# A change to a kernel

A Trainium2 kernel in raw Bass. Each change is traced through the code before it is run; then its result is given, and at the end why.

## The inputs

From the reference program:

~~~python
D_MODEL = 1024
BATCH = 1
SEQ = 512
DEPTH = 1
GRID_W = 64
CTX_LEN = 256
MLA_HEADS = 8
QK_NOPE = 64
QK_ROPE = 32
QK_DIM = QK_NOPE + QK_ROPE
V_DIM = 64
Q_LORA = 384
KV_LORA = 256
ROPE_THETA = 10000.0
Q_BLOCK = 128
F_GROUPS = 4
F_GROUP_DIM = 128
D_F = F_GROUPS * F_GROUP_DIM
OFF_Q = 0
OFF_KV = OFF_Q + Q_LORA
OFF_KPE = OFF_KV + KV_LORA
OFF_F = OFF_KPE + QK_ROPE
OFF_GA = OFF_F + D_F
OFF_GB = OFF_GA + D_MODEL
N_IN = OFF_GB + D_MODEL
N_EXPERTS = 16
D_EXPERT = 512
CAPACITY_FACTOR = 2
EPS = 1e-6
LRU_HEADS = 16
LRU_HEAD_DIM = 64
D_LRU = LRU_HEADS * LRU_HEAD_DIM
SC_GROUPS = 8
SC_GROUP_DIM = 64
D_SC = SC_GROUPS * SC_GROUP_DIM
D_MIX = D_LRU + D_SC
D_IN = 2 * D_LRU + 3 * D_SC
LRU_CONV_WIDTH = 4
SC_CONV_WIDTH = 3
RG_C = 8.0
D_FF = 3 * D_MODEL
FFN_CONV_WIDTH = 3
_drawn_inputs = setup_inputs
def setup_inputs(seed=0):
    out = dict(first_inputs(seed))
    for name, value in second_inputs(seed + 1).items():
        if name != "x":
            out[name + "_2"] = value
    return out
def setup_inputs(seed=0):
    import zlib
    import numpy as np
    out = dict(_drawn_inputs(seed))
    spreads = {}
    factors = {'ctx': 5.746,
     'c_ctx': 4.001,
     'b_mod': 3.425,
     'norm1_g': 8.0,
     'q_a_norm_g': 8.0,
     'kv_a_norm_g': 8.0,
     'w_q_up': 3.367,
     'q_norm_g': 8.0,
     'k_norm_g': 8.0,
     'norm2_g': 7.982,
     'norm1_g_2': 3.651,
     'lru_ba_2': 64.0,
     'lru_bx_2': 64.0,
     'norm2_g_2': 22.408,
     'final_g_2': 7.484,
     'lru_conv_b_2': 8.0}
    for name, (base, spread) in spreads.items():
        noise = np.random.default_rng([zlib.crc32(name.encode()), seed]).standard_normal(out[name].shape)
        drawn = base * np.exp(spread * noise) if base else spread * noise
        out[name] = __import__('jax').numpy.asarray(drawn.astype(out[name].dtype))
    for name, factor in factors.items():
        out[name] = (out[name] * factor).astype(out[name].dtype)
    return out
~~~

## The kernel

This version passes the check below. Parts that the changes do not touch are left out, as marked.

~~~python
import concourse.bass as bass
from concourse import mybir
from contextlib import ExitStack
F32 = mybir.dt.float32
F32R = mybir.dt.float32r
I32 = mybir.dt.int32
U32 = mybir.dt.uint32
ALU = mybir.AluOpType
ACT = mybir.ActivationFunctionType
AX = mybir.AxisListType
P = 128
T = 512
TC = 256
TK = T + TC
D = 1024
KD = D // P
EPS = 1e-6
H = 8
QK = 96
NOPE = 64
ROPE = 32
VD = 64
QL = 384 // P
KL = 256 // P
# ... lines 25 to 37 left out
CH = 2048
NRAW = 4
NHL = 3
NEX = 15
EX_CHUNKS = 12
SECTIONS = [("s1", 19, True), ("mod_b", 16, False), ("wo", 2, True), ("w_out", 4, True),
            ("w_in_2", 14, True), ("w_out_2", 6, True), ("ffn", 36, True)]
B = 128
S1_QKV, S1_KPE, S1_F, S1_DFT = 0, 44 * B, 46 * B, 80 * B
# ... lines 47 to 60 left out
COLS = {}
# ... lines 62 to 66 left out
    COLS[_name] = _n
    _n += _w
NCOLS = _n
class Order:
    def __init__(self):
        self.at = {}
    def add(self, *name):
        assert name not in self.at, name
        self.at[name] = len(self.at)
# ... lines 76 to 79 left out
class Plan:
# ... lines 81 to 107 left out
    def freed_count(self, t):
        return self.freed[t][1]
# ... lines 110 to 135 left out
SPLIT0 = {s: section_start(s, True) for s, _, sp in SECTIONS if sp}
# ... lines 137 to 206 left out
def make_plan():
    p = Plan()
    s1 = SPLIT0["s1"]
# ... lines 210 to 360 left out
    for j in range(KD):
        p.add("mix_o", j, by=("resid_done", RES2 + j + 1), split=blocks(SPLIT0["w_out_2"], j * 12 * B, 12),
              bank=(5, 2, 0, 3, 1, 4, 1, 4)[j])
    w = SPLIT0["ffn"]
# ... lines 365 to 372 left out
PLAN = make_plan()
TILE = PLAN.tiles
LAST = PLAN.last_user
NSPLIT = len(RAW_OF_SPLIT)
def split_due(c):
    due = [LAST["split", c - NHL] + 1] if c >= NHL else [(TILE["rows", 0], TILE["rows", 1], TILE["rows", 1] + 1)[c]]
    if c >= SPLIT0["w_in_2"]:
# ... lines 380 to 384 left out
    if SPLIT0["wo"] <= c < SPLIT0["w_in_2"]:
        due.append(TILE["sT", min(1 + 2 * (c - SPLIT0["wo"]), H - 1), 5])
# ... lines 387 to 391 left out
def build(nc, stream, cols_d, x_d, ctx_d, router_d, wab_d, rope_d, rope_t_d, rot_d, dftc_d, ident_d, iota_d, xt_d, out):
    with ExitStack() as ctx:
        base = 16512
        def at(name, kb, shape, dt=F32):
            return nc.alloc_sbuf_tensor_at(name, shape, dt, offset=base + int(kb * 1024))
        def sem(name):
            return ctx.enter_context(nc.semaphore(name))
        raw = at("raw", 0, [P, NRAW, CH])
        w_hi = at("w_hi", 32, [P, NHL, CH], F32R)
        w_lo = at("w_lo", 56, [P, NHL, CH], F32R)
        ex_ring = at("ex_ring", 0, [P, NEX - 1, CH])
        R = 80
        x1 = at("x1", R + 96, [P, KD, T])
        cols = at("cols", R + 122.75, [P, NCOLS])
# ... lines 406 to 412 left out
        def part(off, n):
            return small[:, off:off + n]
        a1, a1c, a2 = part(0, 8), part(8, 8), part(16, 8)
        eps, csil = part(24, 1), part(32, 16)
        nc8, c8 = part(64, 8), part(72, 8)
        sp_z, sp_s, sp_s2, sp_p = part(80, 8), part(88, 8), part(96, 8), part(104, 8)
        mx2, mxq, gcol = part(112, 8), part(120, 4), part(128, 8)
        ny, rcol, kpe_s = part(136, 10), part(146, 10), part(156, KT)
        shift_r = part(168, NE)
        h_hi = at("h_hi", R + 0, [P, KD, T], F32R)
        h_lo = at("h_lo", R + 16, [P, KD, T], F32R)
        hc_hi = at("hc_hi", R + 32, [P, KD, TC], F32R)
        hc_lo = at("hc_lo", R + 40, [P, KD, TC], F32R)
        x0 = at("x0", R + 48, [P, KD, T])
        c0 = at("c0", R + 64, [P, KD, TC])
        sq_x0 = at("sq_x0", R + 72, [P, KD, T])
        sq_c0 = at("sq_c0", R + 88, [P, KD, TC])
        pre = at("pre", R + 96, [P, 2, T])
        mod_in = [at(f"mod_in{i}", R + kb, [P, KD, 2 * P]) for i, kb in enumerate((0, 16, 8, 24, 32, 40, 72, 80))]
        sum_x = at("sum_x", R + 106, [P, T])
        sum_c = at("sum_c", R + 100, [P, TC])
# ... lines 434 to 436 left out
        ckvg = at("ckvg", R + 54, [P, KL, TK])
        sq_q = at("sq_cq", R + 60, [P, QL, T])
        sq_kv = at("sq_ckv", R + 66, [P, KL, TK])
        cq_hi = at("cq_hi", R + 80, [P, QL, T], F32R)
        cq_lo = at("cq_lo", R + 86, [P, QL, T], F32R)
        ckv_hi = at("ckv_hi", R + 92, [P, KL, TK], F32R)
        ckv_lo = at("ckv_lo", R + 98, [P, KL, TK], F32R)
        f_hi = at("f_hi", R + 32, [P, NF, T], F32R)
        f_lo = at("f_lo", R + 40, [P, NF, T], F32R)
        fc_hi = at("fc_hi", R + 48, [P, 2, 2, 2, 256], F32R)
        fc_lo = at("fc_lo", R + 56, [P, 2, 2, 2, 256], F32R)
        ga = at("ga", R + 48, [P, KD, T])
        gbf = at("gbf", R + 64, [P, KD, T])
# ... lines 450 to 455 stand in the diff
        dftc = at("dftc", R + 119, [P, 256])
        dftc_hi = at("dftc_hi", R + 120, [P, 256], F32R)
        dftc_lo = at("dftc_lo", R + 121, [P, 256], F32R)
        rotm = at("rotm", R + 122, [QK, QK])
        macc = at("macc", R + 104, [P, 4, 2, B])
# ... lines 461 to 468 left out
        k_tok = [at(f"k_tok{t}", R + kb, [P, H, QK]) for t, kb in enumerate((104, 107, 110, 28, 12, 15))]
# ... lines 470 to 475 left out
        k_hi = [at("k_hi0", R + 22, [QK + 1, TK], F32R), at("k_hi1", R + 86, [QK + 1, TK], F32R)]
        k_lo = [at("k_lo0", R + 25, [QK + 1, TK], F32R), at("k_lo1", R + 89, [QK + 1, TK], F32R)]
        probs = [at(f"probs{k}", R + kb, [P, T]) for k, kb in enumerate((92, 94, 96, 32, 42, 44))]
# ... lines 479 to 501 left out
        ex_last = at("ex_last", R + 64, [P, CH])
# ... lines 503 to 551 left out
        first_pre = psum[:, PLAN.bank[TILE["rows", 0]], :]
# ... lines 553 to 558 left out
        w_lo_done = sem("w_lo_done")
# ... lines 560 to 562 left out
        tile_full = sem("tile_full")
        freed_act = sem("freed_act")
        freed_dve = sem("freed_dve")
        hi_done = sem("hi_done")
        lo_done = sem("lo_done")
        cols_in = sem("cols_in")
        consts_in = sem("consts_in")
        ident_in = sem("ident_in")
        cpad_zero = sem("cpad_zero")
# ... lines 572 to 577 stand in the diff
        x_again = sem("x_again")
        wab_in = sem("wab_in")
        silu_done = sem("silu_done")
        sq_done = sem("sq_done")
        sq_added = sem("sq_added")
        group_summed = sem("group_summed")
# ... lines 584 to 586 left out
        act_seq = sem("act_seq")
# ... lines 588 to 642 left out
        freeing = {"act": freed_act, "dve": freed_dve, "lo_done": lo_done, "resid_done": resid_done,
                   "four_done": four_done, "ids_done": ids_done, "kr_done": kr_done, "qtok_done": qtok_done, "ktok_done": ktok_done, "logit_max": logit_max, "rows_copied": rows_copied, "act_done": act_done, "conv_done": conv_done,
                   "pre_done": pre_done, "accg_done": accg_done, "accu_done": accu_done,
                   "modb_done": modb_done, "silu_e": silu_e, "act_t_done": act_t_done,
                   "rcol_done": rcol_done, "lru_b_done": lru_b_done}
        block = ctx.enter_context(nc.Block())
        def col(name, j=0, n=1):
# ... lines 650 to 655 stand in the diff
        def _(sp):
            sp.dma_start(cols[:], cols_d).then_inc(cols_in, 16)
            def load(n, slot):
                sp.dma_start(raw[:, slot, :], stream[n, :, :]).then_inc(raw_full[slot], 16)
            for i in range(4):
                sp.dma_start(x0[:, 2 * i:2 * i + 2, :], x_d[:, 2 * i:2 * i + 2, :]).then_inc(x_in[i], 16)
# ... lines 662 to 681 left out
            sp.dma_start(rope_cs[NOPE:QK, :, :], rope_d).then_inc(consts_in, 16)
            sp.dma_start(rope_t[:], rope_t_d).then_inc(consts_in, 16)
            def refill(n):
                split, k = CHUNKS[n - NRAW]
                if split:
                    sp.wait_ge(w_lo_done, k + 1)
# ... lines 688 to 694 left out
            for i, m in enumerate(EX_FIRST[:-1]):
                if i < NRAW:
                    sp.wait_ge(w_lo_done, CHUNKS[RING_EX - NRAW + i][1] + 1)
                elif i < NRAW + 2 * NHL:
                    sp.wait_ge(tile_full, LAST["split", LAST_SPLIT - NHL + (i - NRAW) // 2] + 1)
# ... lines 700 to 702 left out
            for t, half in X_TOK:
                w = slice(half * T, half * T + T)
                sp.wait_ge(freed_act, PLAN.freed_count(TILE["x_tok", t, half]))
# ... lines 706 to 721 left out
            for n, (half, t) in enumerate(Y_TILES):
# ... lines 723 to 730 left out
        def _(pool):
            nc.gpsimd.memset(cpad[:], 0.0).then_inc(cpad_zero, 1)
            nc.gpsimd.memset(ones[:], 1.0).then_inc(ones_done, 1)
            for s in range(2):
# ... lines 735 to 738 left out
                w = slice(s * CH // 2, (s + 1) * CH // 2)
                nc.gpsimd.tensor_tensor(w_lo[:, 0, w], raw[:, 0, w], w_hi[:, 0, w].bitcast(F32), ALU.subtract)\
                    .then_inc(w_lo_first if s == 0 else w_lo_done, 1)
            def lo(c, slot, raw_slot):
                pool.wait_ge(w_hi_done, c + 1)
                if LAST_SPLIT <= c < LAST_SPLIT + NHL:
                    pool.wait_ge(ex_used, last_in(4 + NHL + slot) + 1)
                if c == LAST_SPLIT + 1:
# ... lines 747 to 751 left out
                    nc.gpsimd.tensor_tensor(w_lo[:, slot, w], raw[:, raw_slot, w], w_hi[:, slot, w].bitcast(F32),
                                            ALU.subtract).then_inc(w_lo_done, 1)
                    return
                nc.gpsimd.tensor_tensor(w_lo[:, slot, :], raw[:, raw_slot, :], w_hi[:, slot, :].bitcast(F32),
                                        ALU.subtract).then_inc(w_lo_done, 1)
# ... lines 757 to 765 left out
            def add_probs(h):
# ... lines 767 to 769 left out
                for k in range(1, KT if h < H - 1 else KT - 1):
                    pool.wait_ge(freed_act, PLAN.freed_count(TILE["sT", h, k]))
# ... lines 772 to 783 left out
        def _(pe):
            mm = nc.tensor.matmul
            seen = [0]
            def open_tile(*name):
                t = TILE[name]
                prev = PLAN.prev[t]
                if prev is not None:
                    pe.wait_ge(freeing[PLAN.freed[prev][0]], PLAN.freed_count(prev))
                return psum[:, PLAN.bank[t], :]
            def weights(base, off, width):
# ... lines 794 to 802 left out
                elif c + 1 > seen[0]:
                    pe.wait_ge(w_lo_done, c + 1)
# ... lines 805 to 810 left out
            def done(ins):
                ins.then_inc(tile_full, 1)
            def project(o, base, off, width, ks, x_of):
                for i, k in enumerate(ks):
                    last = mm3(o, weights(base, off + i * width, width), x_of(k), i == 0, i == len(ks) - 1)
                return last
# ... lines 817 to 824 left out
            def mod_tile(g):
                o = open_tile("mod", g)
                pe.wait_ge(freed_act, PLAN.freed_count(TILE["rows", g]))
                for b in range(4):
                    last = mm(o[:, 2 * b:2 * b + 2], mod_rows[:, g % 2, b * P:(b + 1) * P], col("sel", 0, 2),
                              start=True, stop=True)
                done(last)
            def mod_b_tile(k):
                o = open_tile("mod_b", k)
                pe.wait_ge(macc_done, k + 1)
                for m in range(2):
                    last = mm(o[:, m:m + 1], macc[:, k % 4, m, :], one, start=True, stop=True)
# ... lines 837 to 839 left out
            def idle_products(n, bank):
                for _ in range(n):
                    mm(psum[:, bank, 0:P], ones[:], ones[:], start=True, stop=True)
            def columns(o, at, src, tiles, rows=P, start=True, stop=True):
                for t in range(tiles):
                    last = mm(o[:, at + t:at + t + 1], src[:, t * P:(t + 1) * P], one[0:rows, :],
                              start=start and t == 0, stop=stop, skip_group_check=True)
                return last
            def broadcast(o, at, tiles, rows=P):
                for t in range(tiles):
                    last = mm(o[0:rows, t * P:(t + 1) * P], rcol[:, at + t:at + t + 1].to_broadcast([P, rows]), ident[:],
# ... lines 851 to 856 left out
            def row_sums(o, src, j):
                return mm(o[32 * (j % 4):32 * (j % 4) + 32, :], ones[:, 0:32], src[:, j, :], start=j < 4, stop=j >= 4)
            def sum_columns(name, rows_name, src, tiles):
                o = open_tile(name)
                pe.wait_ge(freed_act, PLAN.freed_count(TILE[rows_name]))
                for t in range(tiles):
                    last = mm(o[:, t:t + 1], src[:, t * P:(t + 1) * P], col("sel"), start=True, stop=True)
# ... lines 864 to 866 left out
            for j in range(KD):
                pe.wait_ge(sq_done, j // 2 + 1)
# ... lines 869 to 880 left out
            s1 = SPLIT0["s1"]
            hx = lambda k: (h_hi[:, k, :], h_lo[:, k, :])
            hcx = lambda k: (hc_hi[:, k, :], hc_lo[:, k, :])
# ... lines 884 to 892 left out
            ks = range(KD)
            first = [open_tile("cq", j) for j in range(QL)] + [open_tile("ckv", j) for j in range(KL)]
            def qkv_step(i, k):
                pe.wait_ge(lo_done, SPLITS["h", k] + 1)
                block = cq_block(i, k) if i < QL else ckv_first_block(i - QL, k)
                return mm3(first[i], weights(s1, block, B), hx(k), k == 0, k == KD - 1)
            for k in range(KD):
                for i in range(QL + KL):
# ... lines 901 to 907 left out
                    if k == 5 and i == 2:
                        o = open_tile("ssqc_rows")
                        pe.wait_ge(sq_done, 5)
                        for j in range(KD):
                            last = row_sums(o[:, 0:TC], sq_c0, j)
                        done(last)
                    if k == 6 and i == 0:
                        sum_columns("ssq_cc", "ssqc_rows", sum_c, TC // P)
                    if k == 6 and i == QL + KL - 1:
                        o = open_tile("bc_c")
# ... lines 918 to 925 stand in the diff
                for k in ks:
                    pe.wait_ge(lo_done, SPLITS["hc", k] + 1)
                    last = mm3(o[:, j * TC:(j + 1) * TC], weights(s1, ckv_block(j, k), B), hcx(k), k == 0, k == KD - 1)
            done(last)
            rope_rows(1)
            pe.wait_ge(consts_in, 16 * 6)
            def fourier_in(g):
                done(project(open_tile("f", g), s1, S1_F + g * 8 * B, B, ks, hx))
# ... lines 934 to 937 left out
            columns(o, TT, sq_kv[:, 0, :], KT, start=False)
            pe.wait_ge(act_seq, 3)
            for t in range(KT):
                last = mm(o[:, TT + KT + t:TT + KT + t + 1], sqk[NOPE:QK, t * P:(t + 1) * P], one[NOPE:QK, :],
                          start=False, stop=True, skip_group_check=True)
            done(last)
            fourier_in(1)
            o3 = open_tile("bc_cq"), open_tile("bc_ckv", 0), open_tile("bc_ckv", 1)
            wait_rcol()
            done(broadcast(o3[0], 0, TT))
# ... lines 948 to 954 stand in the diff
            for g in range(NF + 1):
                if g < NF:
                    pe.wait_ge(lo_done, SPLITS["f", g] + 1)
                    for half in range(2):
                        o = open_tile("f_ch", g, half)
                        for t in range(2):
# ... lines 961 to 964 left out
                if g == 1:
                    o = open_tile("kr")
                    pe.wait_ge(freed_dve, PLAN.freed_count(TILE["rot_k"]))
                    for t in range(KT):
                        last = nc.tensor.transpose(o[:, t * ROPE:(t + 1) * ROPE], kraw[NOPE:QK, t * P:(t + 1) * P],
                                                   ident[NOPE:QK, NOPE:QK])
                    done(last)
                if g >= 1:
                    pe.wait_ge(lo_done, SPLITS["f_ch", g - 1, 1] + 1)
                    for name, part, first, n in (("four_s", 1, FH, FH), ("four", 0, 0, FH + 2)):
                        o = open_tile(name, g - 1)
                        a = slice(part * P, part * P + P)
                        for t in range(TT):
                            x_hi, x_lo = weights(s1, S1_DFT + t * T, T)
                            last = mm3(o[:, 0:n], (fc_hi[:, (g - 1) % 2, t // 2, t % 2, a], fc_lo[:, (g - 1) % 2, t // 2, t % 2, a]),
                                       (x_hi[:, first:first + n], x_lo[:, first:first + n]), t == 0, t == TT - 1)
                        done(last)
            for half in range(2):
                for t in range(TT):
                    o = open_tile("uq", half, t)
                    tok = slice(t * P, t * P + P)
                    for k in range(QL):
                        last = mm3(o[:, 0:QW], (cq_hi[:, k, tok], cq_lo[:, k, tok]), weights(s1, q_block(half, k), QW),
                                   k == 0, k == QL - 1)
                    done(last)
            for j in range(KD):
                done(project(open_tile("ga", j), s1, S1_GA + j * 8 * B, B, ks, hx))
                if j >= 4:
                    mod_b_tile(j - 4)
            for j in range(KD):
                done(project(open_tile("gb", j), s1, S1_GB + j * 8 * B, B, ks, hx))
                mod_b_tile(4 + j)
            pe.wait_ge(lo_done, SPLITS["four", NF - 1] + 1)
            def four_out(j, behind=None):
                o = open_tile("four_o", j)
                for k in range(NF):
                    last = mm3(o, weights(s1, S1_FO[j] + k * B, B), (f_hi[:, k, :], f_lo[:, k, :]), k == 0, k == NF - 1)
# ... lines 1002 to 1008 left out
            def token_rows(o, t, off):
                tok = slice(t * P, t * P + P)
                for k in range(KL):
                    last = mm3(o, (ckv_hi[:, k, tok], ckv_lo[:, k, tok]), weights(s1, off + k * T, T),
                               k == 0, k == KL - 1)
# ... lines 1014 to 1018 left out
            def head_t(h):
# ... lines 1020 to 1024 left out
                for s in range(2):
                    o = open_tile("kT", h, s)
                    for i, t in enumerate(range(0, TT) if s == 0 else range(TT, KT)):
# ... lines 1028 to 1030 left out
            KH = TK // 2
            def max_tile(h, q, s):
# ... lines 1033 to 1035 left out
                done(mm(o[:, 0:KH], q_hi[b][0:QK, q * P:(q + 1) * P], k_hi[b][0:QK, s * KH:(s + 1) * KH],
# ... lines 1037 to 1058 left out
            def pv_pair(h, k):
                if k == 0 and h >= 2:
                    pe.wait_ge(o_sum, h - 1)
                pe.wait_ge(freed_act, PLAN.freed_count(TILE["sT", h, k + 1]))
# ... lines 1063 to 1077 left out
            for h in range(H):
                b = h % 2
                for k in range(KT):
                    o = open_tile("sT", h, k)
                    if k == 0:
                        pe.wait_ge(lo_done, SPLITS["k", h, 1] + 1)
                        pe.wait_ge(freed_act, PLAN.freed_count(TILE["mx_row", h]))
# ... lines 1085 to 1110 left out
            def last_columns(norm, buf, slots):
                pe.wait_ge(sq_done, SQ0 + (norm + 1) * KD)
                columns(psum[:, 7, :], 0, buf[:, (KD - 2) % slots, :], TT, start=False).then_inc(cols_done, 1)
            def group_squares(b):
                for i in range(4):
                    pe.wait_ge(sq_done, SQ0 + KD + 4 * b + i + 1)
# ... lines 1117 to 1171 left out
            pe.wait_ge(freed_act, PLAN.freed_count(TILE["x_tok", TT - 1, 1]))
# ... lines 1173 to 1175 left out
            pe.wait_ge(freed_dve, PLAN.freed_count(TILE["work_t"]))
# ... lines 1177 to 1234 left out
            for i in range(PAIRS):
# ... lines 1236 to 1244 left out
                for c in range(4):
                    if c % 2 == 0:
                        pe.wait_ge(freed_act, PLAN.freed_count(TILE["xe", i, c // 2]))
# ... lines 1248 to 1332 left out
            def bank_free(q, t):
                t -= 5
                if t < 0 and isinstance(q, int) and q == 0:
                    prev = PLAN.prev[FFN0 + t + 5]
                    pe.wait_ge(freeing[PLAN.freed[prev][0]], PLAN.freed_count(prev))
# ... lines 1338 to 1343 left out
            def quarter(q, behind=lambda t: None):
                got = [0]
                def ww(off):
                    c, o = off // CH, off % CH
                    if c + 1 > got[0]:
                        pe.wait_ge(w_lo_done, q * FFN_CHUNKS + ffc + c + 1)
# ... lines 1350 to 1392 left out
            def token_tile(n):
# ... lines 1394 to 1403 left out
                for k in range(4):
                    last = mm(o[:, k * P:(k + 1) * P], x1[:, half * 4 + k, t * P:(t + 1) * P], diag_g[:, half * 4 + k, :],
# ... lines 1406 to 1414 left out
        def _(act):
            A = nc.scalar.activation
            nsplit = [0]
            def split_weights(t):
                while 0 < nsplit[0] < NSPLIT and SPLIT_DUE[nsplit[0]] <= t:
# ... lines 1420 to 1424 left out
                    if LAST_SPLIT <= c < LAST_SPLIT + NHL:
                        act.wait_ge(ex_used, last_in(4 + c % NHL) + 1)
                    A(w_hi[:, c % NHL, :], raw[:, n % NRAW, :], ACT.Copy).then_inc(w_hi_done, 1)
                    nsplit[0] += 1
            def take(*name):
                split_weights(TILE[name])
                full(act, *name)
                return bank(*name)
            def hi(dst, src, **kw):
                A(dst, src, ACT.Identity if "bias" in kw else ACT.Copy, **kw).then_inc(hi_done, 1)
# ... lines 1435 to 1440 left out
            A(csil, col("cond", 0, 16), ACT.Silu)
            act.wait_ge(cpad_zero, 1)
            A(cpad[:, :, 0:2], col("cond", 0, 16).rearrange("p (k c) -> p k c", c=2), ACT.Silu).then_inc(silu_done, 1)
            for i in range(4):
                act.wait_ge(x_in[i], 16)
                A(sq_x0[:, 2 * i:2 * i + 2, :], x0[:, 2 * i:2 * i + 2, :], ACT.Square).then_inc(sq_done, 1)
            def rows_copy(g):
# ... lines 1448 to 1450 left out
                A(mod_rows[:, g % 2, :], o, ACT.Copy).then_inc(freed_act, 1)
            def h_hi_part(j):
                hi_of_pre(h_hi[:, j, :], first_pre if j == 0 else pre[:, j % 2, :], bias=mod[:, j, 0:1])
            A(sum_x[:], take("ssqx_rows"), ACT.Copy).then_inc(freed_act, 1)
            for g in range(4):
                if g == 3:
                    act.wait_ge(ctx_in, 16)
                    A(sq_c0[:], c0[:], ACT.Square).then_inc(sq_done, 1)
                rows_copy(g)
                if g == 0:
                    act.wait_ge(raw_full[0], 16)
                    A(w_hi[:, 0, 0:CH // 2], raw[:, 0, 0:CH // 2], ACT.Copy).then_inc(w_hi_first, 1)
                for j in range(2 * g, 2 * g + 2):
                    h_hi_part(j)
                    if j == 0:
                        A(w_hi[:, 0, CH // 2:CH], raw[:, 0, CH // 2:CH], ACT.Copy).then_inc(w_hi_done, 1)
                        nsplit[0] += 1
            A(sum_c[:], take("ssqc_rows")[:, 0:TC], ACT.Copy).then_inc(freed_act, 1)
            for j in range(KD):
                hi_of_pre(hc_hi[:, j, :], pre[:, j % 2, 0:TC], bias=mod[:, j, 1:2])
            act.wait_ge(consts_in, 16 * 6)
# ... lines 1472 to 1477 stand in the diff
                square(sq_kv[:, j, 0:T], take("ckv", j))
# ... lines 1479 to 1485 stand in the diff
                hi_of_pre(cq_hi[:, j, :], cqg[:, j, :])
            for j in range(KL):
                hi_of_pre(ckv_hi[:, j, :], ckvg[:, j, :])
            hi(f_hi[:, 2, :], take("f", 2))
            hi(f_hi[:, 3, :], take("f", 3))
            for g in range(NF + 1):
                if g < NF:
                    for half in range(2):
                        o = take("f_ch", g, half)
                        if g == 0:
                            act.wait_ge(lo_done, SPLITS["ckv", KL - 1] + 1)
# ... lines 1497 to 1499 left out
                if g >= 1:
                    A(four_sin[:, g % 2, :], take("four_s", g - 1)[:, 0:FH], ACT.Copy).then_inc(freed_act, 1)
# ... lines 1502 to 1504 left out
            for half in range(2):
                for t in range(TT):
# ... lines 1507 to 1510 left out
                    A(sqs_q[:, n % 2, :], o[:, 0:QW], ACT.Square).then_inc(qsq_done, 1)
# ... lines 1512 to 1518 left out
            for t in range(KT):
# ... lines 1520 to 1522 left out
                A(sqs_k[:, t % 2, :], o, ACT.Square).then_inc(ksq_done, 1)
            for t in range(KT):
                A(v[:, t, :], take("v", t), ACT.Copy).then_inc(freed_act, 1)
            def gain(name):
                return cols[0:QK, COLS[name]:COLS[name] + 1]
            def head_hi(h, part):
                if part == 0:
                    hi(q_hi[h % 2][0:QK, :], take("qT", h)[0:QK, :], scale=gain("q_gain"))
                elif part == 1:
                    hi(k_hi[h % 2][0:QK, 0:T], take("kT", h, 0)[0:QK, :], scale=gain("k_gain"))
                else:
                    hi(k_hi[h % 2][0:QK, T:TK], take("kT", h, 1)[0:QK, 0:TC], scale=gain("k_gain"))
            def max_row(h):
                A(q_hi[h % 2][QK:QK + 1, :], take("mx_row", h)[0:1, :], ACT.Copy, scale=-1.0).then_inc(freed_act, 1)
            def output(h):
                act.wait_ge(o_full, h + 1)
                r0 = (h % 2) * VD
                A(att[r0:r0 + VD, h // 2, :], psum[VD - r0:2 * VD - r0, 6 + h % 2, :], ACT.Copy).then_inc(o_raw, 1)
            def output_sums(j):
# ... lines 1542 to 1544 left out
                A(rs[:], o, ACT.Copy).then_inc(freed_act, 1)
            for part in range(3):
                head_hi(0, part)
# ... lines 1548 to 1582 left out
            def residual_squares(names, buf, base, slots=2, part=None, acc=None):
                for j in range(KD):
# ... lines 1585 to 1597 left out
                    A(dst, x1[:, j, :], ACT.Square).then_inc(sq_done, 1)
# ... lines 1599 to 1603 left out
            A(lg_sb[:], take("lg_rows"), ACT.Copy).then_inc(rows_copied, 1)
# ... lines 1605 to 1607 left out
            A(sp_z, sp_z, ACT.Exp, scale=-1.0).then_inc(act_seq, 1)
            for t, half in X_TOK:
                o = take("x_tok", t, half)
                w = slice(half * T, half * T + T)
                A(h2t[:, t, w], o, ACT.Copy, scale=rcol[:, t:t + 1]).then_inc(freed_act, 1)
# ... lines 1613 to 1622 left out
            for i in range(PAIRS):
# ... lines 1624 to 1632 left out
                act.wait_ge(freed_dve, PLAN.freed_count(TILE["gates", i]))
# ... lines 1634 to 1641 left out
            def next_square(j):
                A(sq_8[:, j, :], x1[:, j, :], ACT.Square).then_inc(sq_done, 1)
# ... lines 1644 to 1654 left out
            A(sum_rows[:], psum[:, 6, :], ACT.Copy).then_inc(rows_copied, 1)
            def lru_gates(j):
                A(lru_a[:, j, :], take("lru_r", j), ACT.Sigmoid, bias=col("lru_ba_2", j)).then_inc(freed_act, 1)
# ... lines 1658 to 1662 left out
                act.wait_ge(freed_act, PLAN.freed_count(TILE["lru_r", j]))
                A(lru_v[:, j, :], lru_a[:, j, :], ACT.Tanh, scale=c8[:, j:j + 1]).then_inc(av_done, 1)
            def lru_decay():
                for j in range(LRU):
                    A(lru_a[:, j, :], lru_a[:, j, :], ACT.Exp, scale=nc8[:, j:j + 1]).then_inc(act_seq, 1)
                    act.wait_ge(act_seq, 4 + j + 1)
                    if j >= 2:
                        act.wait_ge(v_ready, j - 1)
                    A(a_sq[j % 2][:], lru_a[:, j, :], ACT.Square).then_inc(a_sq_done, 1)
# ... lines 1672 to 1705 left out
            for q in range(QUARTERS):
                for i in range(FQ):
                    g = q * FQ + i
                    for half, name, acc in ((0, "ff_g", acc_g), (1, "ff_u", acc_u)):
# ... lines 1710 to 1715 left out
                        A(acc[:, g % 2, :], o, ACT.Copy, scale=wcol).then_inc(acc_done, 1)
# ... lines 1717 to 1732 left out
        def _(dve):
# ... lines 1734 to 1744 left out
            def take(*name):
                full(dve, *name)
                return bank(*name)
            def free(ins):
                ins.then_inc(freed_dve, 1)
            V.memset(eps, EPS).then_inc(z_done, 1)
            def mod_evac(g):
                view = lambda t: t.rearrange("p (s m c) -> p s m c", s=2, c=2)
                b = col("b_mod", 0, 2 * KD).rearrange("p (s m) -> p s m", s=2)[:, :, 2 * g:2 * g + 2].unsqueeze(3)\
                    .to_broadcast([P, 2, 2, 2])
                dst = mod[:, 0:2 * KD, :].rearrange("p (s m) c -> p s m c", s=2)[:, :, 2 * g:2 * g + 2, :]
                free(V.tensor_tensor(dst, view(take("mod", g)[:, 0:8]), b, ALU.add))
                dve.wait_ge(freed_dve, PLAN.freed_count(TILE["mod", g]))
            def mod_b_evac(k):
                m = 16 + 2 * k
                V.tensor_tensor(mod[:, m:m + 2, 0], take("mod_b", k)[:, 0:2], col("b_mod", m, 2), ALU.add)\
                    .then_inc(modb_done, 1)
            def modulation_b(c):
# ... lines 1763 to 1771 left out
                for k in range(1, KD):
                    ins = V.scalar_tensor_tensor(out=acc if k < KD - 1 else macc[:, c % 4, :, :], in0=w[:, :, k, :],
# ... lines 1774 to 1814 left out
            def gains(i, a, j, n):
                link(V.scalar_tensor_tensor(out=a[:, j:j + n], in0=mod[:, KD + j:KD + j + n, i], scalar=1.0,
                                            in1=col("norm1_g", j, n), op0=ALU.add, op1=ALU.mult))
# ... lines 1818 to 1825 left out
            norm(KD, mk0(c0, a1c, take("bc_c")[:, 0:TC], "hc"), lo0(hc_lo, hc_hi, 1, "hc", TC))
            dve.wait_ge(act_seq, 1)
            link(V.tensor_tensor(dftc_lo[:], dftc[:], dftc_hi[:].bitcast(F32), ALU.subtract))
            nsq = 5
            for j in range(QL):
                o = take("cq", j)
                nsq += 1
                dve.wait_ge(sq_done, nsq)
                free(V.tensor_scalar(cqg[:, j, :], o, col("q_a_norm_g", j), None, ALU.mult))
            sums = [0]
            def latent_sum(dst, src):
                V.tensor_tensor(dst, dst, src, ALU.add).then_inc(latent_sums, 1)
                sums[0] += 1
                dve.wait_ge(latent_sums, sums[0])
            for j in range(1, QL):
                latent_sum(sq_q[:, 0, :], sq_q[:, j, :])
            for j in range(KL):
                o = take("ckv", j)
                nsq += 1
                dve.wait_ge(sq_done, nsq)
                free(V.tensor_scalar(ckvg[:, j, 0:T], o, col("kv_a_norm_g", j), None, ALU.mult))
            latent_sum(sq_kv[:, 0, 0:T], sq_kv[:, 1, 0:T])
            o = take("ckv_c")
            dve.wait_ge(sq_done, nsq + 1)
            V.tensor_scalar(ckvg[:, 0, T:TK], o[:, 0:TC], col("kv_a_norm_g", 0), None, ALU.mult)
            free(V.tensor_scalar(ckvg[:, 1, T:TK], o[:, TC:T], col("kv_a_norm_g", 1), None, ALU.mult))
            latent_sum(sq_kv[:, 0, T:TK], sq_kv[:, 1, T:TK])
# ... lines 1853 to 1867 stand in the diff
            r = take("bc_cq")
            norm(QL, lambda j: V.tensor_tensor(cqg[:, j, :], cqg[:, j, :], r, ALU.mult),
                 lambda j: lo(cq_lo[:, j, :], cqg[:, j, :], cq_hi[:, j, :], "cq", j))
            r0, r1 = take("bc_ckv", 0), take("bc_ckv", 1)[:, 0:TC]
            def ckv_pre(j):
                V.tensor_tensor(ckvg[:, j, 0:T], ckvg[:, j, 0:T], r0, ALU.mult)
                return V.tensor_tensor(ckvg[:, j, T:TK], ckvg[:, j, T:TK], r1, ALU.mult)
            norm(KL, ckv_pre, lambda j: lo(ckv_lo[:, j, :], ckvg[:, j, :], ckv_hi[:, j, :], "ckv", j))
            o = take("rot_k")
            link(V.tensor_tensor(rk[NOPE:QK, :], o[NOPE:QK, :], rope_cs[NOPE:QK, 1, :], ALU.mult))
            link(V.tensor_tensor(kraw[NOPE:QK, 0:T], kraw[NOPE:QK, 0:T], rope_cs[NOPE:QK, 0, :], ALU.mult))
            free(V.tensor_tensor(kraw[NOPE:QK, 0:T], kraw[NOPE:QK, 0:T], rk[NOPE:QK, :], ALU.add))
            evac_lo(f_lo[:, 2, :], f_hi[:, 2, :], "f", 2)
            evac_lo(f_lo[:, 3, :], f_hi[:, 3, :], "f", 3)
            for g in range(NF + 1):
# ... lines 1883 to 1888 left out
                if g >= 1:
                    dve.wait_ge(freed_act, PLAN.freed_count(TILE["four_s", g - 1]))
# ... lines 1891 to 1896 left out
            V.tensor_copy(kr_tok[:].rearrange("p t d -> p (t d)"), take("kr")[:, 0:KT * ROPE]).then_inc(kr_done, 1)
            for i in range(2):
                w = rope_t[:, i * TT:(i + 1) * TT, :]
                link(V.tensor_tensor(w, w, rope_t[:, 2 * TT + i, :].unsqueeze(1).to_broadcast([P, TT, ROPE]), ALU.mult))
# ... lines 1901 to 1914 left out
            def q_rows(half):
                if half == 1:
                    full(dve, "uq", 1, TT - 1)
                for t in range(TT):
                    o = bank("uq", half, t)[:, 0:QW].rearrange("p (h d) -> p h d", h=HH)
                    o_sw = o[:, :, NOPE:QK].rearrange("p h (a f c) -> p h a f c", a=2, f=2)
# ... lines 1921 to 1923 left out
                    V.tensor_tensor(dst[:, :, NOPE:QK], o[:, :, NOPE:QK],
                                    rope_t[:, t, :].unsqueeze(1).to_broadcast([P, HH, ROPE]), ALU.mult)
                    for f in range(2):
                        ins = V.tensor_tensor(q_sw[:, :, :, f, :], o_sw[:, :, :, 1 - f, :],
                                              sin[:, :, f, :].unsqueeze(1).to_broadcast([P, HH, 2, 8]), ALU.mult)
                    link(ins)
                    link(V.tensor_tensor(dst[:, :, NOPE:QK], dst[:, :, NOPE:QK],
                                         q_sw[:].rearrange("p h a f c -> p h (a f c)"), ALU.add))
                    V.tensor_tensor(dst[:, :, 0:NOPE], o[:, :, 0:NOPE], r.to_broadcast([P, HH, NOPE]), ALU.mult)
                    V.tensor_tensor(dst[:, :, NOPE:QK], dst[:, :, NOPE:QK], r.to_broadcast([P, HH, ROPE]), ALU.mult)\
# ... lines 1934 to 1946 left out
            def four_gate(j):
                o = take("four_o", j)
                dve.wait_ge(freed_act, PLAN.freed_count(TILE["gb", j]))
# ... lines 1950 to 1967 left out
            for t in range(KT):
# ... lines 1969 to 1971 left out
                V.tensor_tensor(k_tok[t][:, :, NOPE:QK], kr_tok[:, t, :].unsqueeze(1).to_broadcast([P, H, ROPE]),
                                r.to_broadcast([P, H, ROPE]), ALU.mult).then_inc(ktok_done, 1)
# ... lines 1974 to 1984 left out
            def maxima(h, behind=None):
# ... lines 1986 to 1991 left out
                dve.wait_ge(freed_dve, PLAN.freed_count(TILE["mx", h, TT - 1, 1]))
# ... lines 1993 to 1998 left out
            def pair_output(j):
                dve.wait_ge(freed_act, PLAN.freed_count(TILE["sums", j]))
# ... lines 2001 to 2029 left out
            for j in range(KD + 1):
                if j < KD:
# ... lines 2032 to 2035 left out
                    dve.wait_ge(freed_dve, PLAN.freed_count(TILE["attn_o", j]))
# ... lines 2037 to 2039 left out
            def residual(j, name, base, scale=None):
                o = take(*name)
                if scale is None:
                    ins = V.tensor_tensor(x1[:, j, :], o, x1[:, j, :], ALU.add)
                else:
                    ins = V.scalar_tensor_tensor(out=x1[:, j, :], in0=o, scalar=scale, in1=x1[:, j, :],
# ... lines 2046 to 2048 left out
            def add_square(norm, j, acc, buf, slots):
                if not 1 <= j < KD - 1:
                    return
                dve.wait_ge(sq_done, SQ0 + norm * KD + j + 1)
# ... lines 2053 to 2065 left out
            def low_part(part, k, gain):
                dve.wait_ge(hi_done, SPLITS[part, k] + 1)
# ... lines 2068 to 2104 left out
            for r in range(CAP // 8):
# ... lines 2106 to 2108 left out
                if r == 0:
                    free(ins)
                    dve.wait_ge(freed_dve, PLAN.freed_count(TILE["aff_t"]))
# ... lines 2112 to 2116 left out
            dve.wait_ge(freed_dve, PLAN.freed_count(TILE["work_t"]))
            free(V.tensor_tensor(slots_tok[:].rearrange("p t e -> p (t e)"), take("ranks")[:, 0:TT * NE],
                                 chosen_t[:].bitcast(F32).rearrange("p t e -> p (t e)"), ALU.mult))
            dve.wait_ge(freed_dve, PLAN.freed_count(TILE["ranks"]))
# ... lines 2121 to 2138 left out
            ins = V.tensor_tensor(slots_r[:], slots[:], chosen[:], ALU.mult)
# ... lines 2140 to 2151 left out
            dve.wait_ge(act_seq, 4)
# ... lines 2153 to 2235 left out
            for j in range(SC):
# ... lines 2237 to 2243 left out
                dve.wait_ge(freed_dve, PLAN.freed_count(TILE["sc_c", j]))
# ... lines 2245 to 2252 left out
                dve.wait_ge(freed_dve, PLAN.freed_count(TILE["sc_x", j]))
# ... lines 2254 to 2280 left out
            for q in range(QUARTERS):
# ... lines 2282 to 2304 left out
                if q == 0:
                    for j in range(KD):
                        V.tensor_scalar(diag_g[:, j, :], ident[:], col("final_g_2", j), None, ALU.mult).then_inc(diag_done, 1)
# ... lines 2308 to 2318 left out
def kernel(**inputs):
# ... lines 2320 to 2331 left out
        for off, p in parts:
# ... lines 2333 to 2383 left out
    s1 = pad(parts, 19 * CH)
# ... lines 2385 to 2414 left out
    cols = np.zeros((P, NCOLS), f)
# ... lines 2416 to 2449 left out
~~~

## The check

Each version is built for the chip and then run in the instruction-level simulator with its race detector on. The run must end, and the outputs must be finite and agree with the reference within bounds. A version can fail by a data race, a semaphore race, a deadlock, NaN or inf, wrong values, a read of memory that it has not written, or a refusal by the build. The simulator fills memory that was never written with NaN and refuses most reads of bytes that still belong to an earlier tile.

## Change 1, to the kernel above

~~~diff
--- before.py
+++ after.py
@@ -450,6 +450,7 @@
         kraw = at("kraw", R + 104, [QK, TK])
         sqk = at("sqk", R + 107, [QK, TK])
         rk = at("rk", R + 110, [QK, T])
+        w_kpe = at("w_kpe", R + 110, [P, KD, 2, ROPE], F32R)
         rope_t = at("rope_t", R + 112, [P, 2 * TT + 2, ROPE])
         kr_tok = at("kr_tok", R + 113.25, [P, KT, ROPE])
         rope_cs = at("rope_cs", R + 115, [QK, 2, T])
@@ -572,6 +573,9 @@
         macc_done = sem("macc_done")
         modb_done = sem("modb_done")
         latent_sums = sem("latent_sums")
+        kpe_packed = sem("kpe_packed")
+        kpe_low = sem("kpe_low")
+        kpe_gained = sem("kpe_gained")
         modin_full = [sem(f"modin_full{i}") for i in range(KD)]
         x_in = [sem(f"x_in{i}") for i in range(4)]
         ctx_in = sem("ctx_in")
@@ -650,6 +654,7 @@
             return cols[:, COLS[name] + j:COLS[name] + j + n]
         def bank(*name):
             return psum[:, PLAN.bank[TILE[name]], :]
+        s1_kpe = SPLIT0["s1"] + S1_KPE // CH, S1_KPE % CH
         def full(eng, *name):
             eng.wait_ge(tile_full, TILE[name] + 1)
         @block.sync
@@ -918,8 +923,14 @@
                         wait_rcol()
                         done(broadcast(o, 0, 2))
             def rope_rows(s):
-                o = open_tile("kpe", s)
-                done(project(o[0:ROPE, 0:TC if s else T], s1, S1_KPE, ROPE, ks, hcx if s else hx))
+                o = open_tile("kpe", s)[:, 0:TC if s else T]
+                pe.wait_ge(kpe_packed, 2)
+                for k in ks:
+                    both = w_kpe[:, k, :, :].rearrange("p s m -> p (s m)")
+                    x_hi, x_lo = (hcx if s else hx)(k)
+                    mm(o[0:2 * ROPE, :], both, x_hi, start=k == 0, stop=False)
+                    last = mm(o[0:2 * ROPE, :], both, x_lo, start=False, stop=k == KD - 1)
+                done(last)
             rope_rows(0)
             o = open_tile("ckv_c")
             for j in range(KL):
@@ -948,7 +959,7 @@
             done(broadcast(o3[1], TT, TT))
             done(broadcast(o3[2], 2 * TT, 2))
             o = open_tile("rot_k")
-            pe.wait_ge(freed_dve, PLAN.freed_count(TILE["kpe", 1]))
+            pe.wait_ge(kpe_gained, 1)
             done(mm(o[0:QK, :], rotm[NOPE:QK, :], kraw[NOPE:QK, 0:T], start=True, stop=True))
             fourier_in(2)
             fourier_in(3)
@@ -1472,6 +1483,11 @@
             A(dftc_hi[:], dftc[:], ACT.Copy).then_inc(act_seq, 1)
             def square(dst, src):
                 A(dst, src, ACT.Square).then_inc(sq_done, 1)
+            c, off = s1_kpe
+            act.wait_ge(w_lo_done, c + 1)
+            for part, w in enumerate((w_hi, w_lo)):
+                A(w_kpe[:, :, part, :], w[:, c % NHL, off:off + KD * ROPE].bitcast(F32).rearrange("p (k m) -> p k m", k=KD),
+                  ACT.Copy).then_inc(kpe_packed, 1)
             for j in range(QL):
                 square(sq_q[:, j, :], take("cq", j))
             for j in range(KL):
@@ -1479,7 +1495,9 @@
             square(sq_kv[:, :, T:TK], take("ckv_c").rearrange("p (j t) -> p j t", j=KL))
             for s in range(2):
                 w = slice(T, TK) if s else slice(0, T)
-                A(sqk[NOPE:QK, w], take("kpe", s)[0:ROPE, 0:w.stop - w.start], ACT.Square).then_inc(act_seq, 1)
+                A(kraw[NOPE:QK, w], take("kpe", s)[ROPE:2 * ROPE, 0:w.stop - w.start], ACT.Copy).then_inc(kpe_low, 1)
+                act.wait_ge(freed_dve, PLAN.freed_count(TILE["kpe", s]))
+                A(sqk[NOPE:QK, w], kraw[NOPE:QK, w], ACT.Square).then_inc(act_seq, 1)
             hi(f_hi[:, 0, :], take("f", 0))
             hi(f_hi[:, 1, :], take("f", 1))
             for j in range(QL):
@@ -1853,15 +1871,18 @@
             for s in range(2):
                 w = slice(0, T) if s == 0 else slice(T, TK)
                 o = take("kpe", s)
-                dve.wait_ge(act_seq, 2 + s)
-                free(V.tensor_scalar(kraw[NOPE:QK, w], o[0:ROPE, 0:TC if s else T],
-                                     cols[NOPE:QK, COLS["k_norm_g"]:COLS["k_norm_g"] + 1], None, ALU.mult))
+                dve.wait_ge(kpe_low, 1 + s)
+                free(V.tensor_tensor(kraw[NOPE:QK, w], o[0:ROPE, 0:TC if s else T], kraw[NOPE:QK, w], ALU.add))
             dve.wait_ge(freed_dve, PLAN.freed_count(TILE["kpe", 1]))
             def evac_lo(dst, hi_part, *name):
                 o = take(*name)
                 dve.wait_ge(hi_done, SPLITS[name] + 1)
                 V.tensor_tensor(dst, o, hi_part.bitcast(F32), ALU.subtract).then_inc(lo_done, 1)
             evac_lo(f_lo[:, 0, :], f_hi[:, 0, :], "f", 0)
+            dve.wait_ge(act_seq, 3)
+            V.tensor_scalar(kraw[NOPE:QK, :], kraw[NOPE:QK, :],
+                            cols[NOPE:QK, COLS["k_norm_g"]:COLS["k_norm_g"] + 1], None, ALU.mult).then_inc(kpe_gained, 1)
+            dve.wait_ge(kpe_gained, 1)
             link(V.tensor_copy(kpe_s, take("ssq_c")[:, TT + KT:TT + 2 * KT]))
             inverse_norms(take("ssq_c"), 10, [(0, 4, 1.0 / (QL * P)), (4, 6, 1.0 / (KL * P))])
             evac_lo(f_lo[:, 1, :], f_hi[:, 1, :], "f", 1)
~~~

### Trace

1. The diff, in order.
 - `w_kpe` is new: `[P, 8, 2, 32]` F32R at R+110, 2048 bytes, R+110 to R+112.
 - `kpe_packed`, `kpe_low` and `kpe_gained` are new semaphores. `s1_kpe` is new.
 - PE `rope_rows` now runs two 64-row products per k from `w_kpe` instead of `project`.
 - `rot_k` waits on `kpe_gained` instead of `freed_dve`.
 - ACT packs `w_kpe` before the `cq` squares.
 - ACT copies rows 32:64 of `kpe` into `kraw`, waits `freed_dve`, then squares `kraw` into `sqk`.
 - DVE adds PSUM rows 0:32 to `kraw`, and applies the gain later, after `act_seq` 3.

2. Indices. `S1_KPE` is 44*128 = 5632. 5632 // 2048 = 2 and the remainder is 1536. The s1 section is first, so c = 2 and slot 2 % 3 = 2. The slice 1536:1792 holds 256 = 8*32 columns and stays within the 2048 chunk. `project` read `off + i * width` with width 32, so the block is k-major, as `"p (k m) -> p k m"` takes it. The packing matches.

3. Arithmetic. For each k the stationary operand is [hi | lo], 64 columns, times `x_hi` and then `x_lo`. Rows 0:32 collect hi·x_hi + hi·x_lo, and rows 32:64 collect lo·x_hi + lo·x_lo. Their sum is the full product. `start=k == 0` stands on the first product only and `stop` on the last of k = 7. Output widths are 512 and 256 fp32, at most one bank. The packed values were already F32R, so copying them into F32R should keep them.

4. Can the packing read slot 2 before chunk 2 or after chunk 5? ACT waits `w_lo_done` for 3, which Pool raises after `w_hi_done` 3. ACT issued the chunk 2 split when a tile at or past `rows 1` + 1 was taken, and `take("ssqc_rows")` precedes this point. Chunk 5 goes to the same slot only in a `take` whose number reaches `LAST["split", 2] + 1`. Chunk 2 also holds f blocks 46 and 47 after the kpe blocks, so that take comes after the kpe tiles. Those need `kpe_packed` 2. Both overwrites are ordered.

5. Does the wait in `rope_rows(0)` close a cycle? ACT reaches the packing after the hc splits, which need `bc_c`. PE issues `bc_c` at k == 6, before `rope_rows(0)`. The w_lo of chunk 2 needs ACT splits already issued. No dependency on a kpe tile appears in the printed lines.

6. Does `w_kpe` share bytes with a live buffer? `rk` covers the same 2 KiB. DVE writes `rk` after `take("rot_k")`, whose `tile_full` count follows both kpe tiles on PE, and the Trainium skill's TensorE page says matmuls complete in program order. `sqk` ends at R+110 and `rope_t` starts at R+112. `k_tok2` is written later. Allocation lines 434 to 436 are left out.

7. Operands. The ACT copy reads PSUM partitions 32:64 and writes SBUF 64:96. The DVE add has one PSUM input and one SBUF input; the skill's PSUM page allows VectorE at most one PSUM tensor input. Its SBUF input and output both start at partition 64. The bank is read by ACT and then by DVE, with `kpe_low` between them, so the two reads do not collide.

8. `kraw`, s = 0: ACT writes 0:512 and raises `kpe_low` to 1. DVE waits 1, adds in place and frees. ACT waits `freed_count(TILE["kpe", 0])` and squares. s = 1: the same on 512:768 with `kpe_low` 2, and `act_seq` goes to 3. The question is whether that free count can be met early. PE finishes `kpe 0`, then `ckv_c`, then `kpe 1`, while DVE frees `ckv_c` first, then `kpe 0`, then `kpe 1`. If the count followed PE order, the free of `ckv_c` would satisfy the wait for `kpe 0`, and the square would meet the DVE add unordered. For `kpe 1` either numbering gives the same total. The count is formed in the Plan lines 81 to 107 and in the `add` calls, which are left out; `by` elsewhere takes an explicit number. The printed lines do not decide this, so it remains an open risk.

9. The gain. DVE waits its own frees through `kpe 1`, then `act_seq` 3, so both squares have read `kraw`. It scales all 768 columns and raises `kpe_gained`. PE's `rot_k` waits 1. The later DVE rotation follows its own wait on `kpe_gained`. The `kr` transposes wait for the free of `rot_k`, which comes after. As before, the squares are taken before the gain.

10. DVE `evac_lo("f", 0)` now stands before the `act_seq` 3 wait. ACT raises `act_seq` to 3 before its `f_hi` 0 copy, so the wait is met. PE waits `act_seq` 3 for the `sqk` columns, and ACT gets there from the kpe frees, which need only `kpe_low`. There is no cycle.

11. `kraw` is now first written by ACT. `sum_x` reaches into R+106, but its PE reads precede the kpe tiles in PE order, and ACT took kpe 0 first. `macc` comes later, after the `kr` transposes on PE's queue.

12. Weighing. The weight packing, the two-part product, the deferred gain and the buffer reuse each close. The riskiest new access is ACT's square of `kraw` for s = 0, closed by `act.wait_ge(freed_dve, PLAN.freed_count(TILE["kpe", s]))` provided the count follows DVE's free order. If it does not, a data race is the failure to expect. On the printed lines the forecast is a pass, with moderate doubt.

Verdict before the run: it passes the check (chance of passing: 57 in 100).

### Result

The version failed with a data race.

~~~text
RaceCondition: Single-core race (core 0)
READ(kraw_96) without proper synchronization with prior op WRITE(kraw_96) which is Activation instruction #44, but this READ is only synchronized with Activation instructions through #43.
Prior Instruction I-7475 : ACT Activation wait:S[tile_full]>=20 out=[dt.float32@kraw_96_set+49152:[[768, 32], [1, 512]]] in=[dt.float32@psum_set+133632:[[4096, 32], [1, 512]], 0, 1, 0] func=ActivationFunctionType.Copy  update:S[kpe_low]++1
Current Instruction I-7477 : ACT Activation wait:S[freed_dve]>=10 out=[dt.float32@sqk_97_set+49152:[[768, 32], [1, 512]]] in=[dt.float32@kraw_96_set+49152:[[768, 32], [1, 512]], 0, 1, 0] func=ActivationFunctionType.Square  update:S[act_seq]++1
~~~

## Trying a fix

Step 8 found it: the Square waits `freed_dve` for 10, the count of `kpe 0` in PE order, while DVE's tenth free (4 `mod`, 3 `cq`, 2 `ckv`, then `ckv_c`) is that of `ckv_c`. The wait covers ACT only through #43, not Copy #44 on `kraw`.

~~~diff
--- before.py
+++ after.py
@@ -1497,5 +1497,6 @@
                 w = slice(T, TK) if s else slice(0, T)
                 A(kraw[NOPE:QK, w], take("kpe", s)[ROPE:2 * ROPE, 0:w.stop - w.start], ACT.Copy).then_inc(kpe_low, 1)
-                act.wait_ge(freed_dve, PLAN.freed_count(TILE["kpe", s]))
+            act.wait_ge(freed_dve, PLAN.freed_count(TILE["kpe", 1]))
+            for w in (slice(0, T), slice(T, TK)):
                 A(sqk[NOPE:QK, w], kraw[NOPE:QK, w], ACT.Square).then_inc(act_seq, 1)
             hi(f_hi[:, 0, :], take("f", 0))
~~~

Both copies now precede one wait for the `kpe 1` free, which is the last of the three in either order, so both squares follow both DVE adds. The adds need only `kpe_low` 1 and 2, and `kpe 1` on PE needs no square, so no cycle appears. `act_seq` still reaches 3. What remains is a fault the race hid: left-out allocations under `w_kpe`, or a split of chunk 5 placed too early. A pass is the likelier outcome. Chance of passing: 82 in 100.

The patched version passed the check.

The pass confirms that the `freed_dve` wait let the first square through too early; the patched version was not run on a chip. The patch cures that: the total for `kpe 1` is the same in either order. It gives up the first square's place ahead of the second copy and add. `open_tile` waits on the same per-tile counts, so the next tile in the bank of `kpe 0` deserves a look; the lines that show which tile that is are left out.

## Why change 1 failed

The deciding rule, from `freed_count(t)` and DVE's printed order: a semaphore carries only a total, so a wait for a tile's count covers that tile only if its free is among that many first frees in the order in which they are issued. Before the change ACT squared PSUM directly and waited for no free, and DVE's own wait was for `kpe 1`, a total that is the same in both orders.

A chip could be harmed: nothing keeps the square after the add, so `sqk` may hold the low part's square.

The trace in hindsight. Step 8 stopped short. It wrote the cause, "the free of `ckv_c` would satisfy the wait for `kpe 0`", but named only the pair with the DVE add and not the reported pair, ACT's square after ACT's own copy. It then left the count open, and step 12 forecast a pass on the proviso that "the count follows DVE's free order". Nothing printed supported that proviso.

The printed code pointed the other way. `eng.wait_ge(tile_full, TILE[name] + 1)` makes tile numbers PE's fill order, and `freed_count(t)` takes only the tile. The lines forming the count are left out, so this was a strong inference; the message confirms it. The order of DVE's frees was printed in full for these tiles.

Step 9 holds as written: `act_seq` 3 proves that both squares ran. It does not show that the first read the finished sum, and the step does not claim it.

To carry over. When a change adds a wait on a shared free count for one tile, number the consumer's frees in its own issue order and compare with the tile order; where the tile's own free comes later than its count says, another tile's free can meet the wait.
